# A change to a kernel

A Trainium2 kernel in Tile. Each change is traced through the code before it is run; then its result is given, and at the end why.

## The inputs

From the reference program:

~~~python
D_MODEL = 2048
BATCH = 1
SEQ = 256
DEPTH = 1
GRID_W = 64
CTX_LEN = 256
MLA_HEADS = 8
Q_LORA = 512
KV_LORA = 256
NOPE_DIM = 128
ROPE_DIM = 64
V_DIM = 128
QK_DIM = NOPE_DIM + ROPE_DIM
ROPE_THETA = 10000.0
Q_BLOCK = 128
CHUNK = 128
SGU_GROUPS = 8
SGU_WIDTH = 1024
SGU_GROUP_DIM = SGU_WIDTH // SGU_GROUPS
D_FF = ((8 * D_MODEL // 3 + 255) // 256) * 256
N_BRANCH = 2
N_MOD = 6
EPS = 1e-6
OFF_KVC = Q_LORA
OFF_U = OFF_KVC + KV_LORA + ROPE_DIM
OFF_V = OFF_U + SGU_WIDTH
OFF_GATE = OFF_V + SGU_WIDTH
IN_COLS = OFF_GATE + N_BRANCH * D_MODEL
kernel_name = "hybrid_mla_sgu_prefix_dit_block"
_first_inputs = setup_inputs
_narrow_inputs = setup_inputs
~~~

The reference program's inputs, by name, type and shape:

~~~text
x: float32 [1, 256, 2048]
c: float32 [1, 2048]
ctx: float32 [1, 256, 2048]
c_ctx: float32 [2048]
w_mod: float32 [1, 2048, 12288]
b_mod: float32 [1, 12288]
norm1_g: float32 [1, 2048]
w_in: float32 [1, 2048, 6976]
q_norm_g: float32 [1, 512]
kv_norm_g: float32 [1, 256]
w_uq: float32 [1, 512, 1536]
w_ukv: float32 [1, 256, 2048]
qk_norm_q: float32 [1, 192]
qk_norm_k: float32 [1, 192]
sgu_norm_g: float32 [1, 1024]
sgu_norm_b: float32 [1, 1024]
w_spatial: float32 [1, 8, 128, 128]
b_spatial: float32 [1, 8, 128]
w_br_attn: float32 [1, 1024, 2048]
w_br_sgu: float32 [1, 1024, 2048]
w_out: float32 [1, 2048, 2048]
norm2_g: float32 [1, 2048]
w_ffn_in: float32 [1, 2048, 11264]
w_ffn_out: float32 [1, 5632, 2048]
~~~

## The kernel

This version passes the check below.

~~~python
from contextlib import ExitStack, nullcontext
import numpy as np
import concourse.bass as bass
import concourse.tile as tile
from concourse import mybir
from concourse._compat import with_exitstack
F32 = mybir.dt.float32
F32R = mybir.dt.float32r
AF = mybir.ActivationFunctionType
ALU = mybir.AluOpType
P = 128
D = 2048
KT = D // P
SEQ = 256
CTX = 256
TOK = SEQ + CTX
GRID_W = 64
HEADS = 8
Q_LORA = 512
KV_LORA = 256
NOPE = 128
ROPE = 64
V_DIM = 128
QK_DIM = NOPE + ROPE
CHUNK = 128
GROUPS = 8
SGU_W = 1024
D_FF = 5632
FT = D_FF // P
EPS = 1e-6
OFF_KVC = Q_LORA
OFF_U = OFF_KVC + KV_LORA + ROPE
OFF_V = OFF_U + SGU_W
OFF_GATE = OFF_V + SGU_W
WCOLS = 2048
WHALF = 1024
RAW_BUFS = 7
W_BUFS = 4
GATE_RATE = 2.4
ATT_RATE = 2.6
SGU_RATE = 0.8
MOD_RATE = 1.3
KGROUPS = [list(range(0, 4)), list(range(4, 10)), list(range(10, 16))]
CTX_AT = 5
NATIVE = {0: (0,), 5: (0,), 6: (0,)}
NT_KV, NT_Q, NT_V, NT_U, NT_G = 3, 4, 8, 8, 32
NT_IN = NT_Q + NT_V + NT_U
RW_BMOD, RW_N2, RW_SG, RW_SB, RW_BSP = 0, 16, 20, 22, 24
PR_BMOD = 0
PR_N1 = 96
PR_N2 = PR_N1 + KT
PR_QN = PR_N2 + KT
PR_KVN = PR_QN + 4
PR_GQ = PR_KVN + 2
PR_GK = PR_GQ + 2
PR_END = PR_GK + 2
CST_END = 2 * P + 12 * 8 + 2 * SEQ + 2
def in_chunks():
    out = []
    for g, ks in enumerate(KGROUPS):
        c = max(1, (WCOLS // P) // len(ks))
        out += [(g, list(range(i, min(i + c, NT_IN)))) for i in range(0, NT_IN, c)]
    return out
@with_exitstack
def block_kernel(
    ctx: ExitStack,
    tc: tile.TileContext,
    xT: bass.AP,
    cxT: bass.AP,
    cT: bass.AP,
    prm_d: bass.AP,
    cst_d: bass.AP,
    wmod1: bass.AP,
    wmod2: bass.AP,
    win: bass.AP,
    wkv: bass.AP,
    wgate: bass.AP,
    wuq: bass.AP,
    wuk: bass.AP,
    wuv: bass.AP,
    wsp: bass.AP,
    rows: bass.AP,
    xN: bass.AP,
    wbrs: bass.AP,
    wbra: bass.AP,
    wout: bass.AP,
    wffi: bass.AP,
    wffo: bass.AP,
    out: bass.AP,
):
    nc = tc.nc
    V = nc.vector
    S = nc.scalar
    cp = ctx.enter_context(tc.tile_pool(name="cp", bufs=1))
    wp = ctx.enter_context(tc.tile_pool(name="wp", bufs=W_BUFS))
    gp = ctx.enter_context(tc.tile_pool(name="gp", bufs=66))
    sp = ctx.enter_context(tc.tile_pool(name="sp", bufs=8))
    dp = ctx.enter_context(tc.tile_pool(name="dp", bufs=1, space=bass.MemoryType.DRAM))
    pm = ctx.enter_context(tc.tile_pool(name="pm", bufs=4, space=bass.MemoryType.PSUM))
    pa = ctx.enter_context(tc.tile_pool(name="pa", bufs=4, space=bass.MemoryType.PSUM))
    cnt = [0]
    def uid():
        cnt[0] += 1
        return cnt[0]
    def slot(dt=F32):
        return gp.tile([P, 512], dt, tag="g", name=f"g{uid()}")
    def small(cols, name):
        return sp.tile([P, cols], F32, tag=name, name=f"{name}{uid()}")
    def mmbank():
        return pm.tile([P, 512], F32, tag="mm", name=f"mm{uid()}")
    def auxbank():
        return pa.tile([P, 512], F32, tag="aux", name=f"ax{uid()}")
    prm = cp.tile([P, PR_END], F32, name="prm")
    c_sb = cp.tile([P, KT, 2], F32, name="c_sb")
    cst = cp.tile([P, CST_END], F32, name="cst")
    nc.sync.dma_start(c_sb, cT)
    ones = cp.tile([P, P], F32, name="ones")
    V.memset(ones, 1.0)
    ident = cst[:, 0:P]
    perm = cst[:, P:2 * P]
    sel = cst[:, 2 * P:2 * P + 96].rearrange("p (a b) -> p a b", b=8)
    rcos = cst[:, 2 * P + 96:2 * P + 96 + SEQ]
    rsin = cst[:, 2 * P + 96 + SEQ:2 * P + 96 + 2 * SEQ]
    sel2 = cst[:, 2 * P + 96 + 2 * SEQ:CST_END]
    def load_act(src):
        out = []
        for p in range(KT // 2):
            t = slot()
            nc.sync.dma_start(t.rearrange("p (k t) -> p k t", k=2), src[p])
            out.append(t)
        return out
    xs = load_act(xT)
    nc.sync.dma_start(prm, prm_d)
    nc.sync.dma_start(cst, cst_d)
    def pcol(i):
        return prm[:, i:i + 1]
    sil = cp.tile([P, KT, 2], F32, name="sil")
    S.activation(sil, c_sb, AF.Silu)
    csp = cp.tile([P, KT * 4 + P], F32R, name="csp")
    V.memset(csp[:, KT * 4:].bitcast(F32), 0.0)
    cs4 = csp[:, 0:KT * 4].rearrange("p (k a b) -> p k a b", a=2, b=2)
    S.activation(cs4[:, :, :, 0], sil, AF.Copy)
    V.tensor_tensor(out=cs4[:, :, :, 1], in0=sil, in1=cs4[:, :, :, 0].bitcast(F32), op=ALU.subtract)
    b1p = cp.tile([P, KT], F32, name="b1p")
    V.tensor_scalar_add(b1p, prm[:, PR_BMOD + KT:PR_BMOD + 2 * KT], 1.0)
    eps = cp.tile([P, 1], F32, name="eps")
    V.memset(eps, EPS)
    class W:
        def __init__(self, src, ncols, split=True):
            self.raw = []
            self.parts = []
            for s in range(0, ncols, WHALF):
                n = min(WHALF, ncols - s)
                raw = wp.tile([P, WHALF], F32, tag="raw", name=f"raw{uid()}", bufs=RAW_BUFS)
                nc.sync.dma_start(raw[:, :n], src[P * s:P * (s + n)].rearrange("(p f) -> p f", p=P))
                self.raw.append(raw)
                if split:
                    hi = wp.tile([P, WHALF], F32R, tag="whi", name=f"whi{uid()}")
                    lo = wp.tile([P, WHALF], F32R, tag="wlo", name=f"wlo{uid()}")
                    S.activation(hi[:, :n], raw[:, :n], AF.Copy)
                    V.tensor_tensor(out=lo[:, :n], in0=raw[:, :n], in1=hi[:, :n].bitcast(F32), op=ALU.subtract)
                    self.parts.append((hi, lo))
        def cols(self, c0, n=P):
            hi, lo = self.parts[c0 // WHALF]
            c0 %= WHALF
            return hi[:, c0:c0 + n], lo[:, c0:c0 + n]
    def flat(ap, off, ncols):
        return ap[off:off + P * ncols]
    def mm(out, lhsT, rhs, start=True, stop=True):
        nc.tensor.matmul(out, lhsT, rhs, start=start, stop=stop)
    def mm3(out, a, b, start, stop):
        mm(out, a[0], b[0], start, False)
        mm(out, a[0], b[1], False, False)
        mm(out, a[1], b[0], False, stop)
    def mm_wide(ps, a, act, start, stop):
        if not stop:
            mm(ps, a[0], act, start, False)
            mm(ps[:, 0:256], a[1], act[:, 0:256], False, False)
        else:
            mm(ps[:, 0:256], a[1], act[:, 0:256], start, False)
            mm(ps, a[0], act, False, True)
    def row_bcast(i):
        t = slot()
        nc.sync.dma_start(t, rows[i:i + 1, :].to_broadcast([P, 512]))
        return t
    def split_to(dst_hi, dst_lo, src):
        S.activation(dst_hi, src, AF.Copy)
        V.tensor_tensor(out=dst_lo, in0=src, in1=dst_hi.bitcast(F32), op=ALU.subtract)
    def hilo(t):
        return t[:, 0:256], t[:, 256:512]
    def rsqrt(dst, var, n):
        pp = dst.shape[0]
        a = slot()[:pp, :n]
        b = slot()[:pp, :n]
        S.activation(a, var, AF.Sqrt)
        V.reciprocal(a, a)
        V.tensor_tensor(out=b, in0=var, in1=a, op=ALU.mult)
        V.scalar_tensor_tensor(out=b, in0=b, scalar=-0.5, in1=a, op0=ALU.mult, op1=ALU.mult)
        V.scalar_tensor_tensor(out=dst, in0=b, scalar=1.5, in1=a, op0=ALU.add, op1=ALU.mult)
    def rms_rstd(dst, ps, dim, n):
        v = slot()[:dst.shape[0], :n]
        V.tensor_scalar(out=v, in0=ps, scalar1=1.0 / dim, scalar2=EPS, op0=ALU.mult, op1=ALU.add)
        rsqrt(dst, v, n)
    rst = cp.tile([P, TOK], F32, name="rst")
    ssum = auxbank()
    def stats(tiles, off):
        for p in range(KT // 2):
            sq = slot()
            S.activation(sq, tiles[p], AF.Square)
            for k in range(2):
                i = 2 * p + k
                mm(ssum[:, off:off + 256], ones, sq[:, k * 256:(k + 1) * 256], i == 0, i == KT - 1)
        rms_rstd(rst[:, off:off + 256], ssum[:, off:off + 256], D, 256)
    stats(xs, 0)
    hs = {}
    hc = {}
    late = []
    def mod1_item(jp, native=()):
        ps = auxbank()
        for s in range(2):
            for half in range(2):
                w = W(flat(wmod1, ((2 * jp + s) * 2 + half) * P * WCOLS, WCOLS), WCOLS, split=s not in native)
                for i in range(8):
                    k = half * 8 + i
                    if s in native:
                        mm(ps[0:2, s * 256:(s + 1) * 256], sil[:, k, :],
                           w.raw[i // 4][:, (i % 4) * 256:(i % 4 + 1) * 256], k == 0, k == KT - 1)
                        continue
                    hi, lo = w.cols(i * 256, 256)
                    st = csp[:, 4 * k:4 * k + P]
                    mm(ps[:, s * 256:(s + 1) * 256], st, hi, k == 0, False)
                    mm(ps[:, s * 256:(s + 1) * 256], st, lo, False, k == KT - 1)
        e = slot()
        mp = auxbank()
        for s in range(2):
            r, sl = (2, ident) if s in native else (4, sel2)
            S.activation(e[0:r, s * 256:(s + 1) * 256], ps[0:r, s * 256:(s + 1) * 256], AF.Copy)
            for i in range(2 * s, 2 * s + 2):
                mm(mp[:, 2 * i:2 * i + 2], e[0:r, i * P:(i + 1) * P], sl[0:r, 0:2])
        m = small(8, "m1")
        def per_ch(c, i):
            return c[:, i + 2 * jp:i + 2 * jp + 2].unsqueeze(2).to_broadcast([P, 2, 2])
        sh = m[:, 0:4].rearrange("p (j s) -> p j s", j=2)
        sc = m[:, 4:8].rearrange("p (j s) -> p j s", j=2)
        V.tensor_tensor(out=sh, in0=mp[:, 0:4].rearrange("p (j s) -> p j s", j=2), in1=per_ch(prm, PR_BMOD), op=ALU.add)
        V.tensor_tensor(out=sc, in0=mp[:, 4:8].rearrange("p (j s) -> p j s", j=2), in1=per_ch(b1p, 0), op=ALU.add)
        V.tensor_tensor(out=sc, in0=sc, in1=per_ch(prm, PR_N1), op=ALU.mult)
        def apply(tiles, store, s):
            hh = slot()
            V.tensor_tensor(out=hh.rearrange("p (k t) -> p k t", k=2),
                            in0=tiles[jp].rearrange("p (k t) -> p k t", k=2),
                            in1=rst[:, s * 256:(s + 1) * 256].unsqueeze(1).to_broadcast([P, 2, 256]),
                            op=ALU.mult)
            for jj in range(2):
                v = hh[:, jj * 256:(jj + 1) * 256]
                S.activation(v, v, AF.Identity, bias=m[:, 2 * jj + s:2 * jj + s + 1],
                             scale=m[:, 4 + 2 * jj + s:5 + 2 * jj + s])
                t = slot(F32R)
                split_to(t[:, 0:256], t[:, 256:512], v)
                store[2 * jp + jj] = t
        apply(xs, hs, 0)
        late.append(lambda: apply(cxs, hc, 1))
        if cxs:
            late.pop()()
    sh2 = cp.tile([P, KT], F32, name="sh2")
    g1b, sc2b, g2b = [], [], []
    def mod2_items():
        for s in (1, 0, 2, 3):
            for b in range(2):
                acc = wp.tile([P, WHALF], F32, tag="acc", name=f"acc{uid()}", bufs=1)
                for k in range(KT):
                    w = W(flat(wmod2, ((s * 2 + b) * KT + k) * P * WHALF, WHALF), WHALF, split=False)
                    if k == 0:
                        V.tensor_scalar_mul(acc, w.raw[0], sil[:, k, 0:1])
                    else:
                        V.scalar_tensor_tensor(out=acc, in0=w.raw[0], scalar=sil[:, k, 0:1], in1=acc,
                                               op0=ALU.mult, op1=ALU.add)
                    if k < KT - 1:
                        yield
                if s == 1:
                    ps = auxbank()
                    for i in range(8):
                        mm(ps[:, i:i + 1], acc[:, i * P:(i + 1) * P], ones[:, 0:1])
                    c0 = PR_BMOD + 3 * KT + b * 8
                    V.tensor_tensor(out=sh2[:, b * 8:(b + 1) * 8], in0=ps[:, 0:8], in1=prm[:, c0:c0 + 8],
                                    op=ALU.add)
                    yield
                    continue
                for h in range(2):
                    bias = row_bcast(RW_BMOD + s * 4 + 2 * b + h)
                    ps = auxbank()
                    mm(ps, ones, acc[:, h * 512:(h + 1) * 512])
                    V.tensor_tensor(out=bias, in0=ps, in1=bias, op=ALU.add)
                    if s == 2:
                        n2 = row_bcast(RW_N2 + 2 * b + h)
                        V.scalar_tensor_tensor(out=bias, in0=bias, scalar=1.0, in1=n2, op0=ALU.add, op1=ALU.mult)
                    (g1b if s == 0 else sc2b if s == 2 else g2b).append(bias)
                yield
    bg = mod2_items()
    bg_state = [0.0, 0]
    def background(rate):
        bg_state[0] += rate
        while bg_state[0] >= 1.0:
            bg_state[0] -= 1.0
            if next(bg, 1) is None:
                bg_state[1] += 1
    def background_until(n):
        while bg_state[1] < n:
            if next(bg, 1) is not None:
                break
            bg_state[1] += 1
    def rotate(dst, t):
        ps = auxbank()
        mm(ps[:, 0:256], perm, t)
        u = slot()[:, 0:256]
        V.tensor_tensor(out=u, in0=ps[:, 0:256], in1=rsin, op=ALU.mult)
        V.tensor_tensor(out=dst, in0=t, in1=rcos, op=ALU.mult)
        V.tensor_tensor(out=dst, in0=dst, in1=u, op=ALU.add)
    qn, kvn = [], []
    kr_sq, krot = slot(), slot()
    def latents(acc_q, acc_kv):
        ps = auxbank()
        for i in range(2):
            sq = slot()
            S.activation(sq, acc_q[i], AF.Square)
            for k in range(2):
                mm(ps[:, 0:256], ones, sq[:, k * 256:(k + 1) * 256], i + k == 0, i + k == 2)
        rq0 = slot()
        rms_rstd(rq0[:, 0:256], ps[:, 0:256], Q_LORA, 256)
        for k in range(4):
            v = slot()[:, 0:256]
            V.scalar_tensor_tensor(out=v, in0=acc_q[k // 2][:, (k % 2) * 256:(k % 2 + 1) * 256],
                                   scalar=pcol(PR_QN + k), in1=rq0[:, 0:256], op0=ALU.mult, op1=ALU.mult)
            t = slot(F32R)
            split_to(t[:, 0:256], t[:, 256:512], v)
            qn.append(t)
        ps = auxbank()
        for k in range(2):
            sq = slot()
            S.activation(sq, acc_kv[k], AF.Square)
            mm(ps, ones, sq, k == 0, k == 1)
        rk0 = slot()
        rms_rstd(rk0, ps, KV_LORA, 512)
        for k in range(2):
            v = slot()
            V.scalar_tensor_tensor(out=v, in0=acc_kv[k], scalar=pcol(PR_KVN + k), in1=rk0,
                                   op0=ALU.mult, op1=ALU.mult)
            hi, lo = slot(F32R), slot(F32R)
            split_to(hi, lo, v)
            kvn.append((hi, lo))
        S.activation(kr_sq, acc_kv[2], AF.Square)
        kg = slot()
        V.tensor_scalar_mul(kg, acc_kv[2], pcol(PR_GK + 1))
        rotate(krot[:, 0:256], kg[:, 0:256])
        V.tensor_copy(krot[:, 256:512], kg[:, 256:512])
    acc = [slot() for _ in range(NT_IN // 2)]
    chunks = in_chunks()
    cxs = []
    ng = len(KGROUPS)
    done = [0]
    off = [0]
    def next_mod1():
        mod1_item(done[0], native=NATIVE.get(done[0], ()))
        done[0] += 1
        if done[0] == CTX_AT:
            cxs.extend(load_act(cxT))
            stats(cxs, 256)
            for f in late:
                f()
            late.clear()
    pcur = {}
    def in_chunk(g, ts):
        ks = KGROUPS[g]
        nk = len(ks)
        n = len(ts) * nk * P
        w = W(flat(win, off[0], n), n)
        off[0] += P * n
        for ti, t in enumerate(ts):
            i, h = divmod(t, 2)
            if h == 0:
                pcur[i] = mmbank()
            ps = pcur[i]
            for ki, k in enumerate(ks):
                mm3(ps[:, h * 256:(h + 1) * 256], w.cols((ti * nk + ki) * P), hilo(hs[k]),
                    ki == 0, ki == nk - 1)
            if h == 1 and g == 0:
                S.activation(acc[i], ps, AF.Copy)
            elif h == 1:
                V.tensor_tensor(out=acc[i], in0=ps, in1=acc[i], op=ALU.add)
    def kv_tile(t):
        w = W(flat(wkv, t * P * WCOLS, WCOLS), WCOLS)
        ps = mmbank()
        for src, o in ((hs, 0), (hc, 256)):
            for k in range(KT):
                mm3(ps[:, o:o + 256], w.cols(k * P), hilo(src[k]), k == 0, k == KT - 1)
        d = slot()
        S.activation(d, ps, AF.Copy)
        return d
    for _ in range(len(KGROUPS[0]) // 2):
        next_mod1()
    for g in range(ng):
        mine = [ts for gg, ts in chunks if gg == g]
        before = done[0]
        nxt = len(KGROUPS[g + 1]) // 2 if g + 1 < ng else 0
        for ci, ts in enumerate(mine):
            if g == ng - 1 and ts[0] >= NT_Q and not qn:
                latents(acc[0:2], [kv_tile(t) for t in range(NT_KV)])
            in_chunk(g, ts)
            while done[0] - before < (ci + 1) * nxt // len(mine):
                next_mod1()
    acc_v = [acc[2 + i] for i in range(4)]
    acc_u = [acc[6 + i] for i in range(4)]
    gates = []
    def gate_items():
        for i in range(NT_G // 2):
            d = slot()
            for h in range(2):
                ps = mmbank()
                w = W(flat(wgate, (2 * i + h) * P * WCOLS, WCOLS), WCOLS)
                for k in range(KT):
                    mm_wide(ps, w.cols(k * P), hs[k], k == 0, k == KT - 1)
                v = d[:, h * 256:(h + 1) * 256]
                S.activation(v, ps[:, 256:512], AF.Copy)
                V.tensor_tensor(out=v, in0=ps[:, 0:256], in1=v, op=ALU.add)
                if h == 1:
                    S.activation(d, d, AF.Sigmoid)
                    gates.append(d)
                yield
    gi = gate_items()
    def gate(n, rate):
        for _ in range(n):
            if next(gi, 1) is None:
                background(rate)
    qss = auxbank()
    qnope = []
    qrot = []
    qsq = []
    for c in range(3):
        w = W(flat(wuq, c * P * WCOLS, WCOLS), WCOLS)
        for i in range(2):
            ps = mmbank()
            for h in range(2):
                for k in range(4):
                    mm3(ps[:, h * 256:(h + 1) * 256], w.cols(((2 * i + h) * 4 + k) * P), hilo(qn[k]),
                        k == 0, k == 3)
            sq = slot()
            S.activation(sq, ps, AF.Square)
            qsq.append(sq)
            d = slot()
            if c < 2:
                S.activation(d, ps, AF.Copy, scale=pcol(PR_GQ))
                qnope.append(d)
            else:
                S.activation(d, ps, AF.Copy, scale=pcol(PR_GQ + 1))
                r = slot()
                for h in range(2):
                    rotate(r[:, h * 256:(h + 1) * 256], d[:, h * 256:(h + 1) * 256])
                    qrot.append(r[:, h * 256:(h + 1) * 256])
        gate(1, GATE_RATE)
    rqs = []
    for qt in range(2):
        for t in range(12):
            mm(qss[:, qt * 8:qt * 8 + 8], qsq[t // 2][:, (t % 2) * 256 + qt * P:(t % 2) * 256 + (qt + 1) * P],
               sel[:, t], t == 0, t == 11)
    rq = cp.tile([P, 16], F32, name="rq")
    rms_rstd(rq, qss[:, 0:16], QK_DIM, 16)
    nrq = cp.tile([P, 16], F32, name="nrq")
    V.tensor_scalar_mul(rq, rq, QK_DIM ** -0.5)
    V.tensor_scalar_mul(nrq, rq, -1.0)
    gate(2, GATE_RATE)
    kss = auxbank()
    mm(kss[0:8, :], ones[0:ROPE, 0:8], kr_sq[0:ROPE, :], True, False)
    kn = []
    w = W(flat(wuk, 0, WCOLS), WCOLS)
    for h in range(HEADS):
        ps = mmbank()
        for half in range(1):
            for k in range(2):
                mm3(ps, w.cols((h * 2 + k) * P), kvn[k], k == 0, k == 1)
        sq = slot()
        S.activation(sq, ps, AF.Square)
        d = slot()
        S.activation(d, ps, AF.Copy, scale=pcol(PR_GK))
        kn.append(d)
        mm(kss[0:8, :], sel[:, h], sq, False, h == HEADS - 1)
    rk = slot()
    rms_rstd(rk[0:8, :], kss[0:8, :], QK_DIM, 512)
    rk_d = dp.tile([HEADS, TOK], F32, name="rk_d")
    nc.gpsimd.dma_start(rk_d, rk[0:8, :])
    vals = []
    w = W(flat(wuv, 0, WCOLS), WCOLS)
    for tt in range(4):
        for half in range(2):
            ps = mmbank()
            for k in range(2):
                a = (kvn[k][0][:, tt * P:(tt + 1) * P], kvn[k][1][:, tt * P:(tt + 1) * P])
                mm3(ps, a, w.cols(k * 1024 + half * 512, 512), k == 0, k == 1)
            d = slot()
            S.activation(d, ps, AF.Copy)
            vals.append(d)
    ao = []
    for h in range(HEADS):
        rkb = slot()
        nc.gpsimd.dma_start(rkb, rk_d[h:h + 1, :].to_broadcast([P, 512]))
        r0 = (h % 2) * ROPE
        pts = []
        for qt in range(2):
            ps = auxbank()
            mm(ps, qnope[h // 2][:, (h % 2) * 256 + qt * P:(h % 2) * 256 + (qt + 1) * P], kn[h], True, False)
            mm(ps, qrot[h // 2][r0:r0 + ROPE, qt * P:(qt + 1) * P], krot[r0:r0 + ROPE, :], False, True)
            t = slot()
            mx = small(1, "mx")
            V.tensor_tensor_reduce(out=t, in0=ps, in1=rkb, scale=1.0, scalar=-3.0e38,
                                   op0=ALU.mult, op1=ALU.max, accum_out=mx)
            col = qt * 8 + h
            nb = small(1, "nb")
            V.tensor_tensor(out=nb, in0=mx, in1=nrq[:, col:col + 1], op=ALU.mult)
            sm = small(1, "sm")
            S.activation(t, t, AF.Exp, bias=nb, scale=rq[:, col:col + 1], accum_out=sm)
            V.reciprocal(sm, sm)
            V.tensor_scalar_mul(t, t, sm)
            tp = auxbank()
            for k in range(4):
                nc.tensor.transpose(tp[:, k * P:(k + 1) * P], t[:, k * P:(k + 1) * P], ident)
            pt = slot()
            S.activation(pt, tp, AF.Copy)
            pts.append(pt)
        ops = auxbank()
        for qt in range(2):
            for k in range(4):
                mm(ops[:, qt * P:(qt + 1) * P], vals[k * 2 + h // 4][:, (h % 4) * P:(h % 4 + 1) * P],
                   pts[qt][:, k * P:(k + 1) * P], k == 0, k == 3)
        t = slot(F32R)
        split_to(t[:, 0:256], t[:, 256:512], ops[:, 0:256])
        ao.append(t)
        gate(2, ATT_RATE)
    sw = [slot() for _ in range(2)]
    for i in range(2):
        nc.sync.dma_start(sw[i], wsp[i])
    sb = [row_bcast(RW_BSP + i) for i in range(2)]
    sg = [row_bcast(RW_SG + i) for i in range(4)]
    for i in range(4):
        S.activation(acc_v[i], acc_v[i], AF.Gelu)
    for i in range(4):
        S.activation(acc_u[i], acc_u[i], AF.Gelu)
    gate(5, SGU_RATE)
    vn = []
    for n in range(2):
        st = small(12, "bst")
        nat = []
        for half in range(2):
            ps = auxbank()
            for i in range(4):
                j = half * 4 + i
                nc.tensor.transpose(ps[:, i * P:(i + 1) * P],
                                    acc_v[j // 2][:, (j % 2) * 256 + n * P:(j % 2) * 256 + (n + 1) * P], ident)
            d = slot()
            S.activation(d, ps, AF.Copy)
            V.bn_stats(out=st[:, half * 6:(half + 1) * 6], in_=d)
            nat.append(d)
        mv = small(2, "bag")
        V.bn_aggr(out=mv, in_=st.rearrange("p (a b) -> p a b", b=6))
        va = small(1, "bva")
        V.tensor_scalar_add(va, mv[:, 1:2], EPS)
        rs = small(1, "brs")
        rsqrt(rs, va, 1)
        for half in range(2):
            d = nat[half]
            V.tensor_scalar(out=d, in0=d, scalar1=mv[:, 0:1], scalar2=rs, op0=ALU.subtract, op1=ALU.mult)
            V.tensor_tensor(out=d, in0=d, in1=sg[half], op=ALU.mult)
            V.tensor_tensor(out=d, in0=d, in1=sg[2 + half], op=ALU.add)
        vn.append(nat)
    sgo = []
    gate(6, SGU_RATE)
    for g in range(GROUPS):
        ps = auxbank()
        for n in range(2):
            mm(ps[:, n * P:(n + 1) * P], vn[n][g // 4][:, (g % 4) * P:(g % 4 + 1) * P],
               sw[g // 4][:, (g % 4) * P:(g % 4 + 1) * P])
        v = slot()[:, 0:256]
        V.tensor_tensor(out=v.rearrange("p (n t) -> p n t", n=2),
                        in0=ps[:, 0:256].rearrange("p (n t) -> p n t", n=2),
                        in1=sb[g // 4][:, (g % 4) * P:(g % 4 + 1) * P].unsqueeze(1).to_broadcast([P, 2, P]),
                        op=ALU.add)
        V.tensor_tensor(out=v, in0=v, in1=acc_u[g // 2][:, (g % 2) * 256:(g % 2 + 1) * 256], op=ALU.mult)
        t = slot(F32R)
        split_to(t[:, 0:256], t[:, 256:512], v)
        sgo.append(t)
    gate_a, gate_b = gates[:8], gates[8:]
    for i in range(8):
        w = W(flat(wbrs, i * P * WCOLS, WCOLS), WCOLS)
        ps = mmbank()
        for j in range(2):
            for k in range(8):
                mm3(ps[:, j * 256:(j + 1) * 256], w.cols((j * 8 + k) * P), hilo(sgo[k]), k == 0, k == 7)
        V.tensor_tensor(out=gate_b[i], in0=ps, in1=gate_b[i], op=ALU.mult)
        background(MOD_RATE)
    xn = [[slot() for _ in range(4)] for _ in range(2)]
    for tt in range(2):
        for cb in range(4):
            nc.sync.dma_start(xn[tt][cb], xN[tt * P:(tt + 1) * P, cb * 512:(cb + 1) * 512])
    mg = []
    for i in range(8):
        w = W(flat(wbra, i * P * WCOLS, WCOLS), WCOLS)
        ps = mmbank()
        for j in range(2):
            for k in range(8):
                mm3(ps[:, j * 256:(j + 1) * 256], w.cols((j * 8 + k) * P), hilo(ao[k]), k == 0, k == 7)
        V.tensor_tensor(out=gate_a[i], in0=ps, in1=gate_a[i], op=ALU.mult)
        V.tensor_tensor(out=gate_a[i], in0=gate_a[i], in1=gate_b[i], op=ALU.add)
        for j in range(2):
            t = slot(F32R)
            split_to(t[:, 0:256], t[:, 256:512], gate_a[i][:, j * 256:(j + 1) * 256])
            mg.append(t)
        background(MOD_RATE)
    def project(src, w_d, cb, nk, rate):
        ps = [mmbank(), mmbank()]
        for c in range(nk // 4):
            w = W(flat(w_d, (cb * (nk // 4) + c) * P * WCOLS, WCOLS), WCOLS)
            order = [(i, tt) for i in range(4) for tt in range(2)]
            if c == nk // 4 - 1:
                order.sort(key=lambda o: o[1])
            for i, tt in order:
                k = c * 4 + i
                a = (src[k][:, tt * P:(tt + 1) * P], src[k][:, 256 + tt * P:256 + (tt + 1) * P])
                mm3(ps[tt], a, w.cols(i * 512, 512), k == 0, k == nk - 1)
            background(rate)
        return ps
    ss = cp.tile([P, 2, 4], F32, name="ss")
    xg = [[None] * 4, [None] * 4]
    def scaled(cb, tt):
        xg[tt][cb] = slot()
        V.tensor_tensor(out=xg[tt][cb], in0=xn[tt][cb], in1=sc2b[cb], op=ALU.mult)
    for cb in range(4):
        if cb == 3:
            background_until(96)
            for i in range(3):
                for tt in range(2):
                    scaled(i, tt)
            warm = small(1, "warm")
            S.activation(warm, ss[:, 1, 2:3], AF.Sqrt)
        ps = project(mg, wout, cb, KT, MOD_RATE if cb < 3 else 0.0)
        for tt in range(2):
            t = slot()
            V.tensor_tensor(out=t, in0=ps[tt], in1=g1b[cb], op=ALU.mult)
            xv = xn[tt][cb]
            V.tensor_tensor(out=xv, in0=t, in1=xv, op=ALU.add)
            S.activation(t, xv, AF.Square, accum_out=ss[:, tt, cb:cb + 1])
    dg = []
    for tt in range(2):
        s2 = small(1, "s2")
        V.tensor_reduce(out=s2, in_=ss[:, tt, :], op=ALU.add, axis=mybir.AxisListType.X)
        r2 = small(1, "r2")
        rms_rstd(r2, s2, D, 1)
        d = sp.tile([P, P], F32, tag="dg", name=f"dg{uid()}", bufs=2)
        V.tensor_scalar_mul(d, ident, r2)
        dg.append(d)
        scaled(3, tt)
    h2 = []
    for kp in range(KT // 2):
        ps = auxbank()
        for jj in range(2):
            k = 2 * kp + jj
            pv = ps[:, jj * 256:(jj + 1) * 256]
            for tt in range(2):
                mm(pv[:, tt * P:(tt + 1) * P], xg[tt][k // 4][:, (k % 4) * P:(k % 4 + 1) * P], dg[tt])
            t = slot(F32R)
            S.activation(t[:, 0:256], pv, AF.Identity, bias=sh2[:, k:k + 1])
            lo = V.scalar_tensor_tensor(out=t[:, 256:512], in0=pv, scalar=sh2[:, k:k + 1],
                                        in1=t[:, 0:256].bitcast(F32), op0=ALU.add, op1=ALU.subtract)
            if k == 5:
                hold = lo
            h2.append(t)
    hid = []
    for f in range(FT):
        v = slot()
        for s in range(2):
            ps = mmbank()
            with tc.issue_after(hold.ins) if 2 * f + s == 1 else nullcontext():
                w = W(flat(wffi, (2 * f + s) * P * WCOLS, WCOLS), WCOLS)
            for k in range(KT):
                mm_wide(ps, w.cols(k * P), h2[k], k == 0, k == KT - 1)
            d = v[:, s * 256:(s + 1) * 256]
            S.activation(d, ps[:, 256:512], AF.Copy)
            V.tensor_tensor(out=d, in0=ps[:, 0:256], in1=d, op=ALU.add)
        S.activation(v[:, 0:256], v[:, 0:256], AF.Silu)
        V.tensor_tensor(out=v[:, 0:256], in0=v[:, 256:512], in1=v[:, 0:256], op=ALU.mult)
        t = slot(F32R)
        split_to(t[:, 0:256], t[:, 256:512], v[:, 0:256])
        hid.append(t)
    for cb in range(4):
        ps = project(hid, wffo, cb, FT, 1.45)
        background_until(96 + 16 * (cb // 2 + 1))
        for tt in range(2):
            t = slot()
            for h in range(0, 512, 256):
                V.tensor_tensor(out=t[:, h:h + 256], in0=ps[tt][:, h:h + 256], in1=g2b[cb][:, h:h + 256], op=ALU.mult)
                V.tensor_tensor(out=t[:, h:h + 256], in0=t[:, h:h + 256], in1=xn[tt][cb][:, h:h + 256], op=ALU.add)
                nc.sync.dma_start(out[tt * P:(tt + 1) * P, cb * 512 + h:cb * 512 + h + 256], t[:, h:h + 256])
def _chunk(a):
    a = a.reshape(P, -1)
    return [np.ascontiguousarray(a[:, i:i + WHALF]).reshape(-1) for i in range(0, a.shape[1], WHALF)]
def _nat(w):
    K, N = w.shape
    a = w.reshape(K // 512, 4, P, N // 512, 512)
    return np.concatenate([
        x for n in range(N // 512) for k in range(K // 512) for x in _chunk(a[k, :, :, n].transpose(1, 0, 2))])
def _pack(w, ktiles, groups):
    K, N = w.shape
    a = w.reshape(K // P, P, N // P, P)
    return np.concatenate([
        x for g in groups for x in _chunk(a[:, :, g][ktiles].transpose(1, 2, 0, 3))])
def _layout(inp):
    f = np.float32
    inp = {k: np.asarray(v) for k, v in inp.items()}
    o = {}
    def actT(a):
        return np.ascontiguousarray(a.T.reshape(KT // 2, 2, P, a.shape[0]).transpose(0, 2, 1, 3))
    o["xT"] = actT(inp["x"][0])
    o["cxT"] = actT(inp["ctx"][0])
    cc = np.stack([inp["c"][0], inp["c_ctx"]], axis=-1)
    o["cT"] = np.ascontiguousarray(cc.reshape(KT, P, 2).transpose(1, 0, 2))
    def cols(v):
        return v.reshape(-1, P).T
    gq, gk = inp["qk_norm_q"][0], inp["qk_norm_k"][0]
    o["prm"] = np.ascontiguousarray(np.concatenate([
        cols(inp["b_mod"][0]), cols(inp["norm1_g"][0]), cols(inp["norm2_g"][0]),
        cols(inp["q_norm_g"][0]), cols(inp["kv_norm_g"][0]),
        cols(gq[:NOPE]), cols(np.tile(gq[NOPE:], 2)),
        cols(gk[:NOPE]), cols(np.tile(gk[NOPE:], 2))], axis=1))
    q = ROPE // 4
    perm = np.zeros((P, P), f)
    for p in range(P):
        b, r = divmod(p, 2 * q)
        perm[b * 2 * q + (r + q) % (2 * q), p] = 1.0
    sel = np.zeros((P, 12, 8), f)
    for h in range(HEADS):
        sel[:, h, h] = 1.0
    for r in range(4):
        sel[:ROPE, 8 + r, 2 * r] = 1.0
        sel[ROPE:, 8 + r, 2 * r + 1] = 1.0
    sel2 = np.zeros((P, 2), f)
    sel2[0:2, 0] = 1.0
    sel2[2:4, 1] = 1.0
    n = np.arange(SEQ)
    nf = ROPE // 4
    freqs = (f(10000.0) ** (-np.arange(nf, dtype=f) / f(nf))).astype(f)
    row = (n // GRID_W).astype(f)[:, None] * freqs[None, :]
    col = (n % GRID_W).astype(f)[:, None] * freqs[None, :]
    cosb, sinb = [], []
    for ang in (row, col):
        c, s = np.cos(ang).astype(f).T, np.sin(ang).astype(f).T
        cosb += [c, c]
        sinb += [-s, s]
    cosb = np.concatenate(cosb * 2, axis=0)
    sinb = np.concatenate(sinb * 2, axis=0)
    o["cst"] = np.ascontiguousarray(np.concatenate([
        np.eye(P, dtype=f), perm, sel.reshape(P, 96), cosb, sinb, sel2], axis=1).astype(f))
    wm = inp["w_mod"][0]
    allk = list(range(KT))
    w1 = wm[:, :2 * D].reshape(2, 8, P, 2, KT // 2, 256)
    o["wmod1"] = np.concatenate([
        x for j in range(KT // 2) for s in range(2) for h in range(2)
        for x in _chunk(w1[h, :, :, s, j].transpose(1, 0, 2))])
    w2 = wm[:, 2 * D:].reshape(KT, P, 4, 2, WHALF)
    o["wmod2"] = np.ascontiguousarray(w2.transpose(2, 3, 0, 1, 4)).reshape(-1)
    wi = inp["w_in"][0]
    kr = wi[:, OFF_KVC + KV_LORA:OFF_U]
    kv = np.concatenate([wi[:, OFF_KVC:OFF_KVC + KV_LORA], kr, kr], axis=1)
    o["wkv"] = _pack(kv, allk, [[t] for t in range(NT_KV)])
    o["wgate"] = _pack(np.ascontiguousarray(wi[:, OFF_GATE:]), allk, [[t] for t in range(NT_G)])
    a = np.concatenate([wi[:, :OFF_KVC], wi[:, OFF_V:OFF_GATE], wi[:, OFF_U:OFF_V]], axis=1)
    a = a.reshape(KT, P, NT_IN, P)
    o["win"] = np.concatenate([
        x for g, ts in in_chunks() for x in _chunk(a[KGROUPS[g]][:, :, ts].transpose(1, 2, 0, 3))])
    wq = inp["w_uq"][0].reshape(Q_LORA, HEADS, QK_DIM)
    wq = np.concatenate([wq[:, :, :NOPE].reshape(Q_LORA, -1), wq[:, :, NOPE:].reshape(Q_LORA, -1)], axis=1)
    o["wuq"] = _pack(wq, list(range(4)), [list(range(4 * c, 4 * c + 4)) for c in range(3)])
    wk = inp["w_ukv"][0].reshape(KV_LORA, HEADS, NOPE + V_DIM)
    o["wuk"] = _pack(wk[:, :, :NOPE].reshape(KV_LORA, -1), [0, 1], [list(range(8))])
    o["wuv"] = np.concatenate(_chunk(wk[:, :, NOPE:].reshape(2, P, HEADS * V_DIM).transpose(1, 0, 2)))
    ws = inp["w_spatial"][0].transpose(2, 0, 1)
    o["wsp"] = np.ascontiguousarray(ws.reshape(P, 2, 512).transpose(1, 0, 2))
    o["rows"] = np.ascontiguousarray(np.concatenate([
        inp["b_mod"][0][2 * D:], inp["norm2_g"][0], inp["sgu_norm_g"][0], inp["sgu_norm_b"][0],
        inp["b_spatial"][0].reshape(-1)]).reshape(-1, 512))
    o["xN"] = np.ascontiguousarray(inp["x"][0])
    pairs = [[2 * i, 2 * i + 1] for i in range(8)]
    o["wbrs"] = _pack(inp["w_br_sgu"][0], list(range(8)), pairs)
    o["wbra"] = _pack(inp["w_br_attn"][0], list(range(8)), pairs)
    o["wout"] = _nat(inp["w_out"][0])
    o["wffi"] = _pack(inp["w_ffn_in"][0], allk, [[s * FT + t] for t in range(FT) for s in range(2)])
    o["wffo"] = _nat(inp["w_ffn_out"][0])
    return o
_INS = ["xT", "cxT", "cT", "prm", "cst", "wmod1", "wmod2", "win", "wkv", "wgate", "wuq", "wuk", "wuv", "wsp", "rows", "xN",
        "wbrs", "wbra", "wout", "wffi", "wffo"]
def kernel(**inputs):
    import numpy as _np
    import concourse.bacc as _bacc
    import concourse.tile as _tile
    from concourse import mybir as _mybir
    from concourse.bass_utils import run_bass_kernel_spmd as _run
    laid = _layout(inputs)
    nc = _bacc.Bacc("TRN2", target_bir_lowering=False, num_devices=1)
    arrays, args = {}, []
    for name in _INS:
        a = _np.ascontiguousarray(laid[name])
        arrays[f"in_{name}_dram"] = a
        args.append(nc.dram_tensor(f"in_{name}_dram", a.shape, _mybir.dt.from_np(a.dtype), kind="ExternalInput").ap())
    args.append(nc.dram_tensor("out_0_dram", (SEQ, D), _mybir.dt.from_np(_np.dtype("float32")),
                               kind="ExternalOutput").ap())
    with _tile.TileContext(nc) as tc:
        block_kernel(tc, *args)
    r = _run(nc, [arrays], core_ids=[0])
    return r.results[0]["out_0_dram"].reshape(1, SEQ, D)
~~~

## The check

Each version is built for the chip and then run in the instruction-level simulator with its race detector on. The run must end, and the outputs must be finite and agree with the reference within bounds. A version can fail by a data race, a semaphore race, a deadlock, NaN or inf, wrong values, a read of memory that it has not written, or a refusal by the build. The simulator fills memory that was never written with NaN and refuses most reads of bytes that still belong to an earlier tile. Tile gives a tile its slot at its first write; tiles of one tag take their slots in the order in which the code first writes them, while other ready work may be reordered; a deadlock over slots is found when the kernel is built. The race detector takes semaphore waits and drains, with what follows from them, as order. Queue order serves between TensorE's matmuls and transposes, except in the row-tile case below; on another engine it does not order a compute instruction's write after an earlier compute instruction's read, whatever the distance. It also counts as data races, when nothing orders them, two engines on one PSUM bank and 32-partition quadrant, reads included; two matmuls from different row tiles of one tiling mode into one bank and quadrant; and two Pool instructions in which different Q7 cores both read or both write the same 16 partitions, the cores being counted from each operand's start partition. A wait on an engine's compute instruction covers its earlier compute instructions. Most reads of SBUF or PSUM bytes last written under another tensor's name are refused, padding included.

## Change 1, to the kernel above

~~~diff
--- before.py
+++ after.py
@@ -35,6 +35,7 @@
 WCOLS = 2048
 WHALF = 1024
 RAW_BUFS = 7
+PM_BUFS = 4
 W_BUFS = 4
 GATE_RATE = 2.4
 ATT_RATE = 2.6
@@ -42,7 +43,6 @@
 MOD_RATE = 1.3
 KGROUPS = [list(range(0, 4)), list(range(4, 10)), list(range(10, 16))]
 CTX_AT = 5
-NATIVE = {0: (0,), 5: (0,), 6: (0,)}
 NT_KV, NT_Q, NT_V, NT_U, NT_G = 3, 4, 8, 8, 32
 NT_IN = NT_Q + NT_V + NT_U
 RW_BMOD, RW_N2, RW_SG, RW_SB, RW_BSP = 0, 16, 20, 22, 24
@@ -54,7 +54,7 @@
 PR_GQ = PR_KVN + 2
 PR_GK = PR_GQ + 2
 PR_END = PR_GK + 2
-CST_END = 2 * P + 12 * 8 + 2 * SEQ + 2
+CST_END = 3 * P + 4 * 8 + 2 * SEQ + 2
 def in_chunks():
     out = []
     for g, ks in enumerate(KGROUPS):
@@ -96,8 +96,8 @@
     gp = ctx.enter_context(tc.tile_pool(name="gp", bufs=66))
     sp = ctx.enter_context(tc.tile_pool(name="sp", bufs=8))
     dp = ctx.enter_context(tc.tile_pool(name="dp", bufs=1, space=bass.MemoryType.DRAM))
-    pm = ctx.enter_context(tc.tile_pool(name="pm", bufs=4, space=bass.MemoryType.PSUM))
-    pa = ctx.enter_context(tc.tile_pool(name="pa", bufs=4, space=bass.MemoryType.PSUM))
+    pm = ctx.enter_context(tc.tile_pool(name="pm", bufs=PM_BUFS, space=bass.MemoryType.PSUM))
+    pa = ctx.enter_context(tc.tile_pool(name="pa", bufs=8 - PM_BUFS, space=bass.MemoryType.PSUM))
     cnt = [0]
     def uid():
         cnt[0] += 1
@@ -118,10 +118,11 @@
     V.memset(ones, 1.0)
     ident = cst[:, 0:P]
     perm = cst[:, P:2 * P]
-    sel = cst[:, 2 * P:2 * P + 96].rearrange("p (a b) -> p a b", b=8)
-    rcos = cst[:, 2 * P + 96:2 * P + 96 + SEQ]
-    rsin = cst[:, 2 * P + 96 + SEQ:2 * P + 96 + 2 * SEQ]
-    sel2 = cst[:, 2 * P + 96 + 2 * SEQ:CST_END]
+    sel = cst[:, 2 * P:2 * P + 32].rearrange("p (a b) -> p a b", b=8)
+    rcos = cst[:, 2 * P + 32:2 * P + 32 + SEQ]
+    rsin = cst[:, 2 * P + 32 + SEQ:2 * P + 32 + 2 * SEQ]
+    quad = cst[:, 2 * P + 32 + 2 * SEQ:3 * P + 32 + 2 * SEQ]
+    sel2 = cst[:, 3 * P + 32 + 2 * SEQ:CST_END]
     def load_act(src):
         out = []
         for p in range(KT // 2):
@@ -134,13 +135,15 @@
     nc.sync.dma_start(cst, cst_d)
     def pcol(i):
         return prm[:, i:i + 1]
-    sil = cp.tile([P, KT, 2], F32, name="sil")
+    silw = cp.tile([P, KT * 2 + 32], F32, name="silw")
+    V.memset(silw[:, KT * 2:], 0.0)
+    sil = silw[:, 0:KT * 2].rearrange("p (k a) -> p k a", a=2)
     S.activation(sil, c_sb, AF.Silu)
-    csp = cp.tile([P, KT * 4 + P], F32R, name="csp")
-    V.memset(csp[:, KT * 4:].bitcast(F32), 0.0)
-    cs4 = csp[:, 0:KT * 4].rearrange("p (k a b) -> p k a b", a=2, b=2)
-    S.activation(cs4[:, :, :, 0], sil, AF.Copy)
-    V.tensor_tensor(out=cs4[:, :, :, 1], in0=sil, in1=cs4[:, :, :, 0].bitcast(F32), op=ALU.subtract)
+    half = cp.tile([P, 32], F32, name="half")
+    V.memset(half, 0.5)
+    unit = cp.tile([P, 64], F32, name="unit")
+    V.memset(unit, 0.0)
+    V.memset(unit[:, 32:33], 1.0)
     b1p = cp.tile([P, KT], F32, name="b1p")
     V.tensor_scalar_add(b1p, prm[:, PR_BMOD + KT:PR_BMOD + 2 * KT], 1.0)
     eps = cp.tile([P, 1], F32, name="eps")
@@ -203,40 +206,38 @@
         rsqrt(dst, v, n)
     rst = cp.tile([P, TOK], F32, name="rst")
     ssum = auxbank()
+    def quads(ps, i, n, lhsT, rhs):
+        q = 32 * (i % 4)
+        mm(ps[q:q + 32], lhsT, rhs, i < 4, i >= n - 4)
     def stats(tiles, off):
+        part = auxbank()
         for p in range(KT // 2):
             sq = slot()
             S.activation(sq, tiles[p], AF.Square)
             for k in range(2):
-                i = 2 * p + k
-                mm(ssum[:, off:off + 256], ones, sq[:, k * 256:(k + 1) * 256], i == 0, i == KT - 1)
+                quads(part[:, 0:256], 2 * p + k, KT, ones[:, 0:32], sq[:, k * 256:(k + 1) * 256])
+        e = slot()
+        S.activation(e[:, 0:256], part[:, 0:256], AF.Copy)
+        mm(ssum[:, off:off + 256], quad, e[:, 0:256])
         rms_rstd(rst[:, off:off + 256], ssum[:, off:off + 256], D, 256)
     stats(xs, 0)
     hs = {}
     hc = {}
     late = []
-    def mod1_item(jp, native=()):
+    def mod1_item(jp):
         ps = auxbank()
         for s in range(2):
-            for half in range(2):
-                w = W(flat(wmod1, ((2 * jp + s) * 2 + half) * P * WCOLS, WCOLS), WCOLS, split=s not in native)
+            for h in range(2):
+                w = W(flat(wmod1, ((2 * jp + s) * 2 + h) * P * WCOLS, WCOLS), WCOLS, split=False)
                 for i in range(8):
-                    k = half * 8 + i
-                    if s in native:
-                        mm(ps[0:2, s * 256:(s + 1) * 256], sil[:, k, :],
-                           w.raw[i // 4][:, (i % 4) * 256:(i % 4 + 1) * 256], k == 0, k == KT - 1)
-                        continue
-                    hi, lo = w.cols(i * 256, 256)
-                    st = csp[:, 4 * k:4 * k + P]
-                    mm(ps[:, s * 256:(s + 1) * 256], st, hi, k == 0, False)
-                    mm(ps[:, s * 256:(s + 1) * 256], st, lo, False, k == KT - 1)
+                    k = h * 8 + i
+                    quads(ps[:, s * 256:(s + 1) * 256], k, KT, silw[:, 2 * k:2 * k + 32],
+                          w.raw[i // 4][:, (i % 4) * 256:(i % 4 + 1) * 256])
         e = slot()
+        S.activation(e, ps, AF.Copy)
         mp = auxbank()
-        for s in range(2):
-            r, sl = (2, ident) if s in native else (4, sel2)
-            S.activation(e[0:r, s * 256:(s + 1) * 256], ps[0:r, s * 256:(s + 1) * 256], AF.Copy)
-            for i in range(2 * s, 2 * s + 2):
-                mm(mp[:, 2 * i:2 * i + 2], e[0:r, i * P:(i + 1) * P], sl[0:r, 0:2])
+        for i in range(4):
+            mm(mp[:, 2 * i:2 * i + 2], e[:, i * P:(i + 1) * P], sel2)
         m = small(8, "m1")
         def per_ch(c, i):
             return c[:, i + 2 * jp:i + 2 * jp + 2].unsqueeze(2).to_broadcast([P, 2, 2])
@@ -360,7 +361,7 @@
     done = [0]
     off = [0]
     def next_mod1():
-        mod1_item(done[0], native=NATIVE.get(done[0], ()))
+        mod1_item(done[0])
         done[0] += 1
         if done[0] == CTX_AT:
             cxs.extend(load_act(cxT))
@@ -461,7 +462,7 @@
     for qt in range(2):
         for t in range(12):
             mm(qss[:, qt * 8:qt * 8 + 8], qsq[t // 2][:, (t % 2) * 256 + qt * P:(t % 2) * 256 + (qt + 1) * P],
-               sel[:, t], t == 0, t == 11)
+               unit[:, 32 - t:40 - t] if t < 8 else sel[:, t - 8], t == 0, t == 11)
     rq = cp.tile([P, 16], F32, name="rq")
     rms_rstd(rq, qss[:, 0:16], QK_DIM, 16)
     nrq = cp.tile([P, 16], F32, name="nrq")
@@ -469,7 +470,8 @@
     V.tensor_scalar_mul(nrq, rq, -1.0)
     gate(2, GATE_RATE)
     kss = auxbank()
-    mm(kss[0:8, :], ones[0:ROPE, 0:8], kr_sq[0:ROPE, :], True, False)
+    for i in range(4):
+        mm(kss[32 * i:32 * i + 32, :], half, kr_sq, True, False)
     kn = []
     w = W(flat(wuk, 0, WCOLS), WCOLS)
     for h in range(HEADS):
@@ -482,11 +484,13 @@
         d = slot()
         S.activation(d, ps, AF.Copy, scale=pcol(PR_GK))
         kn.append(d)
-        mm(kss[0:8, :], sel[:, h], sq, False, h == HEADS - 1)
+        q = 32 * (h % 4)
+        mm(kss[q:q + 32, :], unit[:, 32 - h // 4:64 - h // 4], sq, False, h >= 4)
     rk = slot()
-    rms_rstd(rk[0:8, :], kss[0:8, :], QK_DIM, 512)
+    rms_rstd(rk, kss, QK_DIM, 512)
     rk_d = dp.tile([HEADS, TOK], F32, name="rk_d")
-    nc.gpsimd.dma_start(rk_d, rk[0:8, :])
+    for i in range(4):
+        nc.gpsimd.dma_start(rk_d[2 * i:2 * i + 2, :], rk[32 * i:32 * i + 2, :])
     vals = []
     w = W(flat(wuv, 0, WCOLS), WCOLS)
     for tt in range(4):
@@ -501,7 +505,7 @@
     ao = []
     for h in range(HEADS):
         rkb = slot()
-        nc.gpsimd.dma_start(rkb, rk_d[h:h + 1, :].to_broadcast([P, 512]))
+        nc.gpsimd.dma_start(rkb, rk_d[2 * (h % 4) + h // 4:2 * (h % 4) + h // 4 + 1, :].to_broadcast([P, 512]))
         r0 = (h % 2) * ROPE
         pts = []
         for qt in range(2):
@@ -733,15 +737,15 @@
     for p in range(P):
         b, r = divmod(p, 2 * q)
         perm[b * 2 * q + (r + q) % (2 * q), p] = 1.0
-    sel = np.zeros((P, 12, 8), f)
-    for h in range(HEADS):
-        sel[:, h, h] = 1.0
+    sel = np.zeros((P, 4, 8), f)
     for r in range(4):
-        sel[:ROPE, 8 + r, 2 * r] = 1.0
-        sel[ROPE:, 8 + r, 2 * r + 1] = 1.0
+        sel[:ROPE, r, 2 * r] = 1.0
+        sel[ROPE:, r, 2 * r + 1] = 1.0
     sel2 = np.zeros((P, 2), f)
-    sel2[0:2, 0] = 1.0
-    sel2[2:4, 1] = 1.0
+    sel2[0::32, 0] = 1.0
+    sel2[1::32, 1] = 1.0
+    quad = np.zeros((P, P), f)
+    quad[0::32] = 1.0
     n = np.arange(SEQ)
     nf = ROPE // 4
     freqs = (f(10000.0) ** (-np.arange(nf, dtype=f) / f(nf))).astype(f)
@@ -755,7 +759,7 @@
     cosb = np.concatenate(cosb * 2, axis=0)
     sinb = np.concatenate(sinb * 2, axis=0)
     o["cst"] = np.ascontiguousarray(np.concatenate([
-        np.eye(P, dtype=f), perm, sel.reshape(P, 96), cosb, sinb, sel2], axis=1).astype(f))
+        np.eye(P, dtype=f), perm, sel.reshape(P, 32), cosb, sinb, quad, sel2], axis=1).astype(f))
     wm = inp["w_mod"][0]
     allk = list(range(KT))
     w1 = wm[:, :2 * D].reshape(2, 8, P, 2, KT // 2, 256)
~~~

### Trace

1. The diff in order.
 - `PM_BUFS = 4`: pools `pm` 4 and `pa` 8 - 4 = 4.
 - `NATIVE` goes.
 - `CST_END` and the `cst` views change; `quad` is new and `sel` shrinks to 4 rows.
 - `silw`, `half` and `unit` are new `cp` tiles; `csp` and `cs4` go.
 - `quads` writes 32-partition strips.
 - `stats` uses `part`, `e`, then `ssum`.
 - `mod1_item` always works from raw fp32 weights.
 - The `qss` operand, `kss`, `rk`, the `rk_d` rows and the `rkb` row index change.
 - The host side changes `sel`, `sel2`, `quad` and `cst`.

2. Constants layout. The host concatenates 128 + 128 + 32 + 256 + 256 + 128 + 2 = 930 columns. `CST_END` = 384 + 32 + 512 + 2 = 930. `rcos` starts at 288, `rsin` at 544, `quad` at 800 and ends at 928, and `sel2` is 928:930. Each view meets its block.

3. Space in `cp`. Old: `csp` 768 B, `sil` 128 B, `cst` 3464 B, total 4360. New: `silw` 256, `half` 128, `unit` 256, `cst` 3720, total 4360. With 32-byte padding both come to 4384. No growth. PSUM remains 8 banks.

4. Is every byte of `silw` written before a matmul reads it? The activation fills columns 0 to 31 through `sil`, and `V.memset(silw[:, KT * 2:], 0.0)` fills 32 to 63. The lhsT `silw[:, 2 * k:2 * k + 32]` is 0:32 at k=0, 14:46 at k=7 and 30:62 at k=15. All are inside 64 columns and written under this name. The vector readers `sil[:, k, 0:1]` still see the same shape.

5. `quads` with n=16. i=0 gives q=0 start; i=3 gives q=96 start; i=4 returns to q=0 accumulating; i=12 to 15 stop. Each strip gets four matmuls. Does the start at q=32 wipe the q=0 sum? The Trainium skill's PSUM page gives the cleared zone as the bank times the quadrants the matmul writes, so a 32-row output clears only its own quadrant. In `mod1_item`, s=1 starts at columns 256 of the same bank and clears the bits of s=0 there, but the s=0 sums are complete and the data stays. No later matmul adds to them.

6. Legality of the strips. lhsT is [128, 32], rhs [128, 256] or [128, 512], all fp32, and the outputs start at 0, 32, 64 and 96. The Trainium skill's TensorE page lists exactly those four starts for an output and takes the column tile from them. All contract over 128 partitions, so only column tiles differ. The row-tile conflict on one bank does not arise.

7. `mod1_item` values. Row q of the strip holds the `c` product for the k values of that strip, row q+1 the `c_ctx` product, and the other rows hold finite products of other columns. `sel2[0::32, 0]` and `sel2[1::32, 1]` are one, so `mp[:, 2i:2i+2]` sums rows 0, 32, 64, 96 and 1, 33, 65, 97. Unselected rows meet zero and are finite. `S.activation(e, ps, AF.Copy)` reads 128 partitions by 512 columns; s=0 and s=1 with four strips each cover them all. The weight offset uses `h` where `half` stood, and `w.raw[i // 4]` runs over two raw tiles. `(i % 4) * 256` tops out at 768:1024, full width.

8. `stats`. Each strip row holds the sum over its four k. `quad[0::32] = 1.0` makes every output row the sum of rows 0, 32, 64 and 96 of `e`, so `ssum[:, off:off + 256]` is the complete sum, broadcast. For off=256 the start clears bits of the old half, already consumed and never accumulated again.

9. Can the extra `part` block the four `aux` slots? First writes go `part`, then `ssum`. In items 0 to 4 the live set is `ssum`, `ps`, `mp`: three. At `done[0] == CTX_AT`, `part` needs a slot while `ssum` lives and old `ps` and `mp` end without needing it. The part-to-`e`-to-`ssum` chain closes. In `gp`, at that time `xs` 8, `cxs` 8, `hs` 10, `acc` 10 at most, plus transients, stays well below 66, so `e` finds a slot. Raw tiles are consumed by matmuls in code order, two per `W` of seven.

10. `half` is a block-level name that loops also rebind. Does a `for half` run before its use? `mod1_item` now uses `h`, and the first block-level loop is `for half in range(1)` inside the `kn` loop, after the four `mm(kss[32 * i:32 * i + 32, :], half, kr_sq, True, False)`. At that use `half` is still the tile, holding 0.5 in all 32 columns. `quad` and `quads` are distinct names.

11. `kss` values. `wkv` concatenates `kr, kr`, so `kr_sq` repeats its 64 rows twice; 0.5 times the 128-row sum equals the single sum. For h=0 to 3, `unit[:, 32:64]` has its one at index 0, adding into row q. For h=4 to 7, `unit[:, 31:63]` has it at index 1, row q+1. h=5 lands on row 33. Each strip starts once, and stops at h >= 4. Remaining rows hold only the rope sum, so the square root in `rms_rstd(rk, kss, QK_DIM, 512)` sees positive finite numbers in all 128 rows.

12. The DRAM path. `rk_d[2i:2i+2]` takes `rk[32i:32i+2]`, so head h sits at 2*(h%4)+h//4: h=0 at 0, h=4 at 1, h=5 at 3, h=7 at 7. The read uses the same expression. i=0..3 writes all eight rows before any read in the trace. `rk_d` is a tile, so the four writes and the broadcast reads get semaphores; the DMA page warns that a shared queue would not order them, and the tile dependency supplies the wait.

13. `qss`. t=0 uses `unit[:, 32:40]`, index 0; t=7 uses `unit[:, 25:33]`, index 7; t=8 to 11 use `sel[:, 0]` to `sel[:, 3]`, whose ones are at 2r and 2r+1. These equal the old selectors. The two memsets of `unit` overlap in column 32 on one engine; both are tile writes, so the second is ordered after the first.

14. Removed names: `csp`, `cs4`, `NATIVE` and the old `sel[:, h]` have no remaining reader. The fp32 path replaces a split product, so accuracy does not fall.

15. The riskiest new access is the set of four column strips accumulating in one bank. The per-quadrant clear and `i < 4` close it, and the row permutation of `rk_d` is consistent on both sides. The forecast is a pass, with slight doubt about the build's handling of the strip at 96.

Verdict before the run: it passes the check (chance of passing: 90 in 100).

### Result

The version passed the check.

## Why change 1 passed

A near version deadlocked:

~~~text
DeadlockException: Deadlock detected!
Tile g2161_12000 (needed by I-12001, InstActivation from kernel.py::188) is waiting for a slot of tag 'g' of pool 'gp' (bufs=66); all of that tag's slots are held by g1213_6372, g1214_6373, g1215_6374, g1216_6375, g1217_6376, g1218_6377, g1219_6378, g1220_6379, g1467_7718, g1468_7723, g1470_7729, g1471_7734, g1473_7740, g1474_7745, g1476_7751, g1477_7756, g1479_7762, g1480_7767, g1482_7773, g1483_7778, g1485_7784, g1486_7789, g1488_7795, g1489_7800, g1505_7900, g1521_8000, g1537_8100, g1553_8200, g1569_8300, g1585_8400, g1601_8500, g1617_8600, g1633_8700, g1649_8800, g1665_8900, g1681_9000, g1 [cut]
[cut]
~~~

From that version to this one (the hunks that bear on the fault; 13 others are left out):

~~~diff
--- before.py
+++ after.py
@@ -36,5 +36,5 @@
 WHALF = 1024
 RAW_BUFS = 7
-PM_BUFS = 3
+PM_BUFS = 4
 W_BUFS = 4
 GATE_RATE = 2.4
~~~

The tightest place is slot use of tag `g` in the `hid` loop, whose lines the change leaves alone. There `xn` holds 8 tiles and `h2` 16, and each `f` adds one `hid` tile. Names advance 16 per `f` from g1505, so g2161 is the tile of f=41, written in `split_to`. Held then: 8 + 16 + 41 + the current `v` = 66 of 66. The cut list shows the 8, the 16 and the start of the `hid` run; the rest is counted from the code.

Progress needs `h2` freed. Its remaining readers are the matmuls of f=42 and f=43, two `mmbank()` tiles each, so four. They write PSUM and need no `g` slot, so they can run ahead while `v` and `t` wait. Both banks of f=41 are already evacuated. `PM_BUFS = 4` gives four banks, so all four groups finish and 16 slots return. With `PM_BUFS = 3` the last group has no bank until the first bank of f=42 is evacuated into `v` of f=42, which needs a slot: a cycle. The parent's `bufs=4` already gave this.

The deciding rule is slot release after a tile's last accessor, from the code and the build message.

The trace in hindsight. The decisive count is missing: step 3 closes with "PSUM remains 8 banks" and step 9 counts `gp` only at `done[0] == CTX_AT`, never in the `hid` loop, where 66 of 66 slots fill and the split of the 8 banks decides. The pass was therefore forecast without its tightest margin. Steps 4 to 8 and 10 to 13 do close the column strips, `half`, and the `rk_d` rows. The result settles step 15's doubt about the strip at 96 for the build and the simulator; a chip was not run.

To carry over. When a change names or splits PSUM pool depths, count the fullest SBUF tag even in untouched loops: where slots run out, check whether the free banks let every remaining reader of the long-lived tiles run ahead.
